# A change to a kernel

A Trainium2 kernel in raw Bass. Each change is traced through the code before it is run; then its result is given, and at the end why.

## The inputs

From the reference program:

~~~python
D_MODEL = 1024
BATCH = 1
SEQ = 1024
DEPTH = 1
DEC_BATCH = 8
DEC_SEQ = 1
PAST_LEN = 8192
PAGE_SIZE = 128
N_MEM = 256
D_MIX = D_MODEL
D_CONV = D_MIX // 2
D_GLA = D_MIX - D_CONV
CONV_W = 31
GLA_HEADS = 4
GLA_DK = D_GLA // 2 // GLA_HEADS
GLA_DV = D_GLA // GLA_HEADS
GLA_RANK = 16
GLA_TAU = 16.0
GLA_CHUNK = 16
XA_HEADS = 4
XA_HD = D_MODEL // XA_HEADS
D_FF = 4 * D_MODEL
EPS = 1e-6
D_IN = 2 * D_CONV + 2 * GLA_HEADS * GLA_DK + GLA_HEADS * GLA_DV + D_GLA + GLA_RANK
kernel_name = 'hybrid_conformer_gla_xattn_decoder_step'
_drawn_inputs = setup_inputs
def setup_inputs(seed: int = 0) -> dict:
    key = jax.random.key(seed)
    ks = jax.random.split(key, 32)
    f32 = jnp.float32
    def nrm(k, shape, scale):
        return scale * jax.random.normal(k, shape, f32)
    return {
        'x_prompt': nrm(ks[0], (BATCH, SEQ, D_MODEL), 1.0),
        'x_sample': nrm(ks[1], (DEC_BATCH, DEC_SEQ, D_MODEL), 1.0),
        'cache_conv': nrm(ks[2], (DEPTH, DEC_BATCH, CONV_W - 1, D_CONV), 0.5),
        'state_gla': nrm(ks[3], (DEPTH, DEC_BATCH, GLA_HEADS, GLA_DK, GLA_DV), 1.0),
        'cache_mem_k': nrm(ks[4], (DEPTH, DEC_BATCH, N_MEM, XA_HEADS, XA_HD), 1.0),
        'cache_mem_v': nrm(ks[5], (DEPTH, DEC_BATCH, N_MEM, XA_HEADS, XA_HD), 1.0),
        'mem_prompt': nrm(ks[6], (BATCH, N_MEM, D_MODEL), 1.0),
        'norm_mix_g': 1.0 + nrm(ks[7], (DEPTH, D_MODEL), 0.02),
        'w_in': nrm(ks[8], (DEPTH, D_MODEL, D_IN), D_MODEL ** -0.5),
        'w_alpha': nrm(ks[9], (DEPTH, GLA_RANK, GLA_HEADS * GLA_DK), GLA_RANK ** -0.5),
        'b_alpha': nrm(ks[10], (DEPTH, GLA_HEADS * GLA_DK), 0.1),
        'w_dw': nrm(ks[11], (DEPTH, CONV_W, D_CONV), CONV_W ** -0.5),
        'b_dw': nrm(ks[12], (DEPTH, D_CONV), 0.02),
        'conv_ln_g': 1.0 + nrm(ks[13], (DEPTH, D_CONV), 0.02),
        'conv_ln_b': nrm(ks[14], (DEPTH, D_CONV), 0.02),
        'gla_norm_g': 1.0 + nrm(ks[15], (DEPTH, GLA_DV), 0.02),
        'w_out': nrm(ks[16], (DEPTH, D_MIX, D_MODEL), D_MIX ** -0.5),
        'norm_xa_g': 1.0 + nrm(ks[17], (DEPTH, D_MODEL), 0.02),
        'mem_norm_g': 1.0 + nrm(ks[18], (DEPTH, D_MODEL), 0.02),
        'w_xq': nrm(ks[19], (DEPTH, D_MODEL, D_MODEL), D_MODEL ** -0.5),
        'w_xk': nrm(ks[20], (DEPTH, D_MODEL, D_MODEL), D_MODEL ** -0.5),
        'w_xv': nrm(ks[21], (DEPTH, D_MODEL, D_MODEL), D_MODEL ** -0.5),
        'w_xo': nrm(ks[22], (DEPTH, D_MODEL, D_MODEL), D_MODEL ** -0.5),
        'norm_ffn_g': 1.0 + nrm(ks[23], (DEPTH, D_MODEL), 0.02),
        'w_up': nrm(ks[24], (DEPTH, D_MODEL, D_FF), D_MODEL ** -0.5),
        'w_down': nrm(ks[25], (DEPTH, D_FF, D_MODEL), D_FF ** -0.5),
        'final_g': 1.0 + nrm(ks[26], (D_MODEL,), 0.02),
    }
def setup_inputs(seed=0):
    import zlib
    import numpy as np
    out = dict(_drawn_inputs(seed))
    spreads = {}
    factors = {'b_dw': 3.599,
     'conv_ln_g': 5.849,
     'conv_ln_b': 7.665,
     'gla_norm_g': 6.857,
     'norm_xa_g': 8.0,
     'mem_norm_g': 2.897,
     'norm_ffn_g': 3.363,
     'final_g': 2.745}
    for name, (base, spread) in spreads.items():
        noise = np.random.default_rng([zlib.crc32(name.encode()), seed]).standard_normal(out[name].shape)
        drawn = base * np.exp(spread * noise) if base else spread * noise
        out[name] = __import__('jax').numpy.asarray(drawn.astype(out[name].dtype))
    for name, factor in factors.items():
        out[name] = (out[name] * factor).astype(out[name].dtype)
    return out
~~~

## The kernel

This version passes the check below. Parts that the changes do not touch are left out, as marked.

~~~python
from contextlib import ExitStack
import concourse.bass as bass
from concourse import mybir
F32 = mybir.dt.float32
F32R = mybir.dt.float32r
I8 = mybir.dt.int8
ALU = mybir.AluOpType
ACT = mybir.ActivationFunctionType
AX = mybir.AxisListType.X
P = 128
D = 1024
KT = D // P
SEQ = 1024
NS = 8
T = NS + SEQ
NB = 3
CB = T // NB
MEM = 256
EPS = 1e-6
DC = 512
CT = DC // P
CW = 31
H = 4
DK = 64
DV = 128
RANK = 16
TAU = 16.0
C = 128
NC_ = SEQ // C
HD = 256
FG = 4
T_KV = 0
T_IN = 16
N_IN = 21
I_A, I_K, I_Q, I_V, I_R = 8, 9, 11, 13, 17
T_OUT = T_IN + N_IN
# ... lines 37 to 41 left out
N_TAPS = CT * CW
ORDER = [("kv", n) for n in range(4)]
for _i in range(12):
    ORDER += [("in", _i), ("kv", 4 + _i)]
ORDER += [("in", _i) for _i in range(12, N_IN)]
# ... lines 47 to 61 stand in the diff
MISC = {name: n for n, name in enumerate(name for p in sorted(AFTER) for name in AFTER[p])}
TAPS_DVE = [(m, w) for m in (0, 2, 3) for w in range(CW)]
TAPS_POOL = [(1, w) for w in range(CW)]
def taps_after(p):
    def upto(q):
        first, last = PLACE["in", 1] + 1, PLACE["in", 12]
# ... lines 68 to 74 left out
P_BDW, P_LNG, P_LNB, P_GLAG, P_BAL = 40, 44, 48, 52, 53
P_WDW = 55
NPAR = P_WDW + CT * CW
def build(nc, a, o):
    names = ExitStack()
    with names:
        base = (nc.sbuf_base + 31) // 32 * 32
        def at(name, offset, shape, dt=F32):
            return nc.alloc_sbuf_tensor_at(name, shape, dt, offset=base + offset)
        def sem(name):
            return names.enter_context(nc.semaphore(name))
        SPLIT = KT * 2 * T * 4
        a_op = at("a_op", 0, [P, KT, 2, T], F32R)
        o1 = SPLIT
        w_split = at("w_split", o1, [P, 2, 2, KT, P], F32R)
        o1 += 2 * 2 * KT * P * 4
        w_raw = at("w_raw", o1, [P, 2, KT, P])
# ... lines 92 to 98 left out
        tmp = at("tmp", o1, [P, 2, T])
# ... lines 100 to 102 left out
        ones = at("ones", o1 + 512, [P, P])
        par = at("par", o1 + 1024, [P, NPAR])
# ... lines 105 to 107 left out
        walpha = at("walpha", o2, [RANK, 2 * P])
        o2 += 1024
        small = at("small", o2, [P, 192])
# ... lines 111 to 118 left out
        o_q = o_y + CT * T * 4
# ... lines 120 to 125 left out
        conv_smp = at("conv_smp", o_cs, [P, CT, NS, CW])
        conv_y = at("conv_y", o_y, [P, CT, T])
        q_t = at("q_t", o_q, [P, 2, T])
        k_t = at("k_t", o_k, [P, 2, T])
        la = at("la", o_z, [P, 2, T])
        v_tok = at("v_tok", o_v, [P, NC_, DC])
        r_t = at("r_t", o_r, [P, H, T])
# ... lines 133 to 135 left out
        x_in = at("x_in", o_y, [P, KT, T])
# ... lines 137 to 141 left out
        msq = at("msq", o_z, [P, KT, MEM])
        sc_t = at("sc_t", o_u, [P, 2, NC_, 2, C])
# ... lines 144 to 150 stand in the diff
        kv = at("kv", ox, [P, 2, 2, 4, MEM], F32R)
        pt = at("pt", ox + 16384, [P, 2, 2, 512], F32R)
        ex = at("ex", ox + 24576, [P, NC_, MEM])
        qzs = at("qzs", o1, [P, KT, 320])
        pz = at("pz", o1 + KT * 320 * 4, [P, 2, H, 80])
        o_cache = o1 + KT * 320 * 4 + 2560
        NCS = 6
# ... lines 158 to 160 left out
        PS = [names.enter_context(nc.psum_tensor(f"ps{i}", [P, NB, 512], F32)) for i in range(2)]
        M = [names.enter_context(nc.psum_tensor(f"m{i}", [P, 512], F32)) for i in range(2)]
        x_part = [sem(f"x_part{i}") for i in range(4)]
# ... lines 164 to 167 left out
        conv_st, conv_lo, gla_lo = sem("conv_st"), sem("conv_lo"), sem("gla_lo")
        zero_s, qzero = sem("zero_s"), sem("qzero")
        goo_s = sem("goo_s")
        vsp, vb_in, smp_s = sem("vsp"), sem("vb_in"), sem("smp_s")
        kx_s2, xr = sem("kx_s2"), [sem("xr0"), sem("xr1")]
        par_in, x_in_s, wa_in, cs_in, st_in = (sem(n) for n in ("par_in", "x_in_s", "wa_in", "cs_in", "st_in"))
        consts, eps_s = sem("consts"), sem("eps_s")
        w_in = [sem("w_in0"), sem("w_in1")]
        w_hi, w_lo = sem("w_hi"), sem("w_lo")
        tile_done = sem("tile_done")
        ps_free = sem("ps_free")
        op_hi, op_lo = sem("op_hi"), sem("op_lo")
# ... lines 180 to 186 left out
        sig_s, u_s, silu_s = sem("sig_s"), sem("u_s"), sem("silu_s")
# ... lines 188 to 190 left out
        yn_s = sem("yn_s")
        lsub_s, lexp_s, lev_s, pp_s, sel_s = (sem(n) for n in ("lsub_s", "lexp_s", "lev_s", "pp_s", "sel_s"))
        qk_in_s, kx_s, qi_s, kt_s, ktr_s, kvp_s, dec_s, st_s, go_s, gor_s = (sem(n) for n in (
            "qk_in_s", "kx_s", "qi_s", "kt_s", "ktr_s", "kvp_s", "dec_s", "st_s", "go_s", "gor_s"))
        ks_s, ksr_s, vb_s, ov_s, stn_s, os_s, osr_s, sdec_s = (sem(n) for n in (
            "ks_s", "ksr_s", "vb_s", "ov_s", "stn_s", "os_s", "osr_s", "sdec_s"))
        gsq_s, gn_s, gnr_s, grs_s, gm_s = (sem(n) for n in ("gsq_s", "gn_s", "gnr_s", "grs_s", "gm_s"))
# ... lines 198 to 207 left out
        def cols(ap):
            return ap.rearrange("p (b c) -> p b c", b=NB)
        def pcols(i):
            return PS[i][:, :, 0:CB]
        def prompt(t2):
            return t2[:, :, NS:T]
        def o_cols(h):
            return small[:, 160:192].rearrange("p (a s b) -> p a s b", a=2, b=2)[:, h // 2, :, h % 2]
        NR = NC_ // 2
# ... lines 217 to 222 left out
        def wait_read(eng, name):
            _, b, n = misc(name)
            eng.wait_ge(misc_free[b], n + 1)
        def unit(u):
# ... lines 227 to 234 left out
        v_spill = nc.dram_tensor("v_spill", (NS, DC), F32, kind="Internal").ap()
        x_spill = nc.dram_tensor("x_spill", (P, KT, T), F32, kind="Internal").ap()
        block = names.enter_context(nc.Block())
        @block.sync
        def _(sp):
            sp.dma_start(m_raw[:, 0:4, :], a["mem"][:, 0:4, :]).then_inc(m_part[0], 16)
# ... lines 241 to 247 stand in the diff
            sp.dma_start(m_raw[:, 4:8, :], a["mem"][:, 4:8, :]).then_inc(m_part[1], 16)
            load_w(1, 1, False)
            for t in range(2, T_XO + 2):
                load_w(t, t % 2)
                for q in range(4):
                    if t == PLACE["kv", 2 * q + 1] + 4:
                        sp.wait_ge(ps_free, PLACE["kv", 2 * q + 1] + 1)
# ... lines 255 to 313 left out
        def _(gp):
            n = 0
            def link(ins):
                nonlocal n
                n += 1
                ins.then_inc(link_g, 1)
                gp.wait_ge(link_g, n)
# ... lines 321 to 329 left out
            for l, s in enumerate(LEVELS):
# ... lines 331 to 333 left out
                link(gp.affine_select(out=odd, in_=odd, compare_op=ALU.is_ge, fill=0.0,
                                      base=0, pattern=[[-2 * s, nb], [0, s]], channel_multiplier=1))
                link(gp.affine_select(out=odd, in_=odd, compare_op=ALU.is_ge, fill=0.0,
                                      base=s if s == 1 else s - 1, pattern=[[2 * s, nb], [0, s]], channel_multiplier=-1))
            link(gp.memset(keep[:, :], 1))
# ... lines 339 to 346 stand in the diff
                ee, eo = even_odd(tmp[:, pair, 0:SEQ], s)
                if u == 2:
                    gp.wait_ge(yn_s, CT)
                if u >= 4:
                    wait_full(gp, ("unit", u - 2, 1))
                if s == 1:
                    gp.tensor_tensor(ee, bo, be, ALU.subtract).then_inc(lsub_s, 1)
                    gp.memset(eo, 0.0).then_inc(lsub_s, 1)
# ... lines 355 to 360 left out
            for p in range(T_OUT):
                lo(p + 2, p % 2)
                for j in range(*taps_after(p)[1]):
                    m, w = TAPS_POOL[j]
                    gp.wait_ge(prod_s, j + 1)
                    if w == 0:
                        gp.engine_nop().then_inc(pool_tap, 1)
# ... lines 368 to 378 stand in the diff
                    if u >= 2 and u + 2 < N_UNITS:
                        level_sub(u + 2)
            for m in range(CT):
                gp.wait_ge(op_hi, 16 + m + 1)
                gp.tensor_tensor(a_op[:, m, 1, :], conv_y[:, m, :], a_op[:, m, 0, :].bitcast(F32), ALU.subtract).then_inc(conv_lo, 1)
            gp.wait_ge(dec_s, 2)
            gp.wait_ge(smp_s, 1)
            gp.wait_ge(vb_in, 64)
# ... lines 387 to 391 left out
            for pair in range(2):
                db = small[:, 16 + pair * NS:16 + (pair + 1) * NS].unsqueeze(2).broadcast_to([P, NS, DV])
                s3 = st_smp[:, pair, :].rearrange("p (s v) -> p s v", s=NS)
# ... lines 395 to 405 left out
        def _(act):
            n = 0
            def link(ins):
                nonlocal n
                n += 1
                ins.then_inc(link_a, 1)
                act.wait_ge(link_a, n)
            def w_high(t, slot, count=None):
                if isinstance(t, int) and t >= N_T:
                    return
                act.wait_ge(w_in[slot], ((t // 2) if isinstance(t, int) else count) * 16 + 16)
                if not isinstance(t, int) or t >= 2:
                    act.wait_ge(tile_done, t - 1)
                act.activation(w_split[:, slot, 0, :, :], w_raw[:, slot, :, :], ACT.Copy).then_inc(w_hi, 1)
            def norm(k, n_sums, width=None):
                blocks = [(b * CB, CB) for b in range(NB)] if width is None else [(0, width)]
                for j, (c0, w) in enumerate(blocks):
                    act.wait_ge(sum_s, n_sums + j + 1)
                    act.activation(rstd[:, c0:c0 + w], M[j % 2][:, 0:w], ACT.Ln, bias=small[:, 128:129],
                                   scale=1.0 / D).then_inc(sumr_s, 1)
# ... lines 426 to 442 stand in the diff
            w_high(1, 1)
            act.wait_ge(eps_s, 1)
            act.wait_ge(sum_s, 1)
            act.activation(m_rstd[:, :], M[0][:, 0:MEM], ACT.Ln, bias=small[:, 128:129], scale=1.0 / D).then_inc(sumr_s, 1)
            act.wait_ge(sumr_s, 1)
            act.activation(m_rstd[:, :], m_rstd[:, :], ACT.Exp, scale=-0.5).then_inc(rstd_s, 1)
            def square(src, dst_first, j, n0):
                if j == 0:
                    act.activation(acc[:, :], src, ACT.Square).then_inc(sq_s, 1)
                else:
                    if j >= 3:
                        act.wait_ge(acc_s, n0 + j - 1)
                    act.activation(tmp[:, j % 2, :], src, ACT.Square).then_inc(sq_s, 1)
            for k in range(KT):
                if k % 2 == 0:
# ... lines 458 to 466 stand in the diff
            def read(name, src, dst, **kw):
                bank, b, _ = misc(name)
                wait_full(act, name)
# ... lines 470 to 480 stand in the diff
                    m, w = TAPS_POOL[j]
                    tap = par[:, P_WDW + m * CW + w:P_WDW + m * CW + w + 1]
# ... lines 483 to 487 left out
                    if w == 0:
                        act.activation(conv_y[:, m, NS:T], conv_in[:, m, w:w + SEQ], ACT.Identity,
                                       bias=par[:, P_BDW + m:P_BDW + m + 1], scale=tap).then_inc(prod_s, 1)
# ... lines 491 to 501 left out
                for name in AFTER.get(p, ()):
# ... lines 503 to 514 left out
                    if name[0] == "mean":
                        j = name[1]
                        read(name, lambda b: b[:, 0:CB], tmp[:, 0, j * CB:(j + 1) * CB], scale=1.0 / DC)
                        if j == NB - 1:
                            for m in range(CT):
# ... lines 520 to 522 left out
                                dst = acc[:, :] if m == 0 else tmp[:, 1, :]
                                act.activation(dst, conv_y[:, m, :], ACT.Square).then_inc(lsq_s, 1)
                    if name[0] == "var":
# ... lines 526 to 528 left out
                        act.activation(tmp[:, 0, j * CB:(j + 1) * CB], bank[:, 0:CB], ACT.Ln,
                                       bias=small[:, 128:129], scale=1.0 / DC).then_inc(misc_free[b], 1)
                        if j == NB - 1:
                            wait_read(act, ("var", 1))
                            wait_read(act, ("var", 2))
                            act.activation(tmp[:, 0, :], tmp[:, 0, :], ACT.Exp, scale=-0.5).then_inc(lnr_s, 1)
                            level_exp(2)
                            level_exp(3)
                for u in UNITS_AFTER.get(p, ()):
# ... lines 538 to 555 stand in the diff
                act.activation(a_op[:, m, 0, :], conv_y[:, m, :], ACT.Copy).then_inc(op_hi, 1)
            for g in range(4):
                act.wait_ge(qi_s, 1)
                read(("kt", g), lambda b: b[:, :].rearrange("p (c a n) -> p c a n", c=2, a=2), k_in[:, 2 * g:2 * g + 2, :, :])
            for r in range(NR):
# ... lines 561 to 582 stand in the diff
                act.wait_ge(ps_free, t + 1)
                if gain is not None:
                    act.activation(b_op[:, m, 0, :], x_res[:, m, :], ACT.Copy,
                                   scale=par[:, gain + m:gain + m + 1]).then_inc(op_hi, 1)
                square(x_res[:, m, :], None, m, n_sq)
# ... lines 588 to 664 left out
                act.dma_start(o["y"][:, m, :], x_res[:, m, :]).then_inc(out_s, 16)
# ... lines 666 to 683 stand in the diff
            def no_wait(k):
                return None
            def sums(need, n_sums, width=None):
                pe.wait_ge(acc_s, need)
                for j, (c0, w) in enumerate(ALL if width is None else [(0, width)]):
# ... lines 689 to 696 left out
            def mv_turn(g):
                def ops(bank):
                    for j in range(2):
                        for mt in range(2):
                            last = pe.transpose(bank[:, (2 * mt + j) * P:(2 * mt + j + 1) * P],
# ... lines 702 to 742 left out
            for p in range(T_OUT):
# ... lines 744 to 755 left out
                for name in AFTER.get(p, ()):
# ... lines 757 to 768 left out
                    if name[0] == "var":
                        pe.wait_ge(lacc_s, CT)
                        channel_sum(*name)
                    if name[0] == "unit":
                        unit_scores(*name[1:])
# ... lines 774 to 781 stand in the diff
                    pe.wait_ge(st_s, 4 * (c - 1))
                for pair in range(2):
# ... lines 784 to 801 stand in the diff
                        last = pe.matmul(dst, v_tok[:, c, h * DV:(h + 1) * DV], sc_t[:, pair, c, par_, :], start=True, stop=(c == 0))
                        if c >= 1:
# ... lines 804 to 809 stand in the diff
                for pair in range(2):
                    for s in range(NS):
                        j = pair * NS + s
                        last = pe.matmul(bank[:, 2 * j:2 * j + 2], st_smp[:, pair, s * DV:(s + 1) * DV],
# ... lines 814 to 834 stand in the diff
                    tile_product(t, t % 2, b_op, ALL, wait_lo(16) if t == T_XQ else no_wait)
# ... lines 836 to 838 left out
            for h in range(H):
# ... lines 840 to 930 left out
        def _(dve):
            n = 0
            def link(ins):
                nonlocal n
                n += 1
                ins.then_inc(link_v, 1)
                dve.wait_ge(link_v, n)
            dve.memset(small[:, 128:129], EPS).then_inc(eps_s, 1)
            def low(dst, src, gain, hi, sem_, need):
                dve.wait_ge(sem_, need)
                if gain is None:
                    return dve.tensor_tensor(dst, src, hi.bitcast(F32), ALU.subtract)
                return dve.scalar_tensor_tensor(out=dst, in0=src, scalar=gain, in1=hi.bitcast(F32),
                                                op0=ALU.mult, op1=ALU.subtract)
# ... lines 945 to 949 left out
            def kv_evac(n):
                p = PLACE["kv", n]
                dve.wait_ge(tile_done, p + 1)
                if n == 0:
                    dve.wait_ge(rstd_s, 1)
                g = n // 2
                if n < 8:
                    dst = m_out[:, g % 2, n % 2, :]
                    if g >= 2 and n % 2 == 0:
                        dve.wait_ge(kvst, 16 * (g - 1))
                else:
                    dst = mvt[:, g % 2, n % 2, :]
                    if g >= 6 and n % 2 == 0:
                        wait_full(dve, ("mv", g - 6))
                dve.tensor_tensor(dst, PS[p % 2][:, 0, 0:MEM], m_rstd[:, :], ALU.mult).then_inc(ps_free, 1)
# ... lines 965 to 978 stand in the diff
                src = conv_in[:, m, w:w + SEQ]
                t_ = par[:, P_WDW + m * CW + w:P_WDW + m * CW + w + 1]
                if w == 0:
                    link(dve.tensor_scalar(dst, src, t_, par[:, P_BDW + m:P_BDW + m + 1], ALU.mult, ALU.add))
                else:
                    link(dve.scalar_tensor_tensor(out=dst, in0=src, scalar=t_, in1=dst, op0=ALU.mult, op1=ALU.add))
            def level_mul(u):
# ... lines 986 to 996 left out
                for par_ in range(2):
                    rows = slice(DK * par_, DK * (par_ + 1))
                    s_ = max(s, 1)
                    dst = qz[u % 2][rows, :].rearrange("p (c a n s) -> p c a n s", c=NC_, a=2, s=s_)[:, :, par_, :, :]
# ... lines 1001 to 1006 left out
            def level_select(u, g):
# ... lines 1008 to 1010 left out
                wait_full(dve, ("unit", u, g))
                dst = sc_t[:, pair, 4 * g:4 * g + 4, :, :].rearrange("p c a (n e s) -> p (c a) n e s", e=2, s=s_)
                e = 0 if l == 0 else 1
                mk = even_odd(mask[:, l, :], s_)[e].unsqueeze(1).broadcast_to([P, 8, C // (2 * s_), s_])
# ... lines 1015 to 1020 stand in the diff
                    dve.wait_ge(tile_done, p + 1)
                    if i == 0:
                        dve.wait_ge(rstd_s, 2)
                        link(dve.memset(conv_in[:, :, 0:CW - 1], 0.0))
# ... lines 1025 to 1045 left out
                    elif i < I_R:
# ... lines 1047 to 1053 left out
                        dve.tensor_tensor(cols(r_t[:, 2 + m % 2, :]), ps, cols(rstd[:, :]), ALU.mult).then_inc(ps_free, 1)
                    else:
                        if i == I_R:
                            dve.wait_ge(pool_tap, CW)
                        if i >= I_R + 2:
                            wait_full(dve, ("v", 3, 2))
# ... lines 1060 to 1065 stand in the diff
                        bank, bk, _ = misc(("z", j))
                        wait_full(dve, ("z", j))
                        dve.tensor_scalar(la[:, pair, b * CB:(b + 1) * CB], bank[:, 0:CB],
                                          par[:, P_BAL + pair:P_BAL + pair + 1], None, ALU.add).then_inc(misc_free[bk], 1)
                if kind == "in" and i == I_Q:
# ... lines 1071 to 1076 left out
                if kind == "in" and i == I_V:
                    link(dve.tensor_copy(small[:, 64:80].rearrange("p (a s) -> p a s", a=2), k_t[:, :, 0:NS]))
                    link(dve.memset(small[:, 80:112], 0.0))
                    for par_ in range(2):
                        rows = slice(DK * par_, DK * (par_ + 1))
                        dst = small[rows, 80:112].rearrange("p (a s b) -> p a s b", a=2, b=2)[:, :, :, par_]
# ... lines 1083 to 1100 stand in the diff
                        dve.tensor_tensor(conv_y[:, m, :], conv_y[:, m, :], tmp[:, 0, :], ALU.subtract).then_inc(mean_s, 1)
                    for m in range(CT):
                        dve.wait_ge(lsq_s, m + 1)
                        if m == 0:
                            dve.engine_nop().then_inc(lacc_s, 1)
# ... lines 1106 to 1112 stand in the diff
                    dve.wait_ge(conv_st, 32)
                    for u in range(2):
                        link(dve.memset(qz[u][:, :], 0.0) if u else dve.memset(qz[0], 0.0))
                    level_mul(0)
                for u in UNITS_AFTER.get(p, ()):
# ... lines 1118 to 1120 left out
                    if u + 1 < N_UNITS and u != 0:
                        level_mul(u + 1)
# ... lines 1123 to 1138 stand in the diff
                    kvp = PS[0][p0:p0 + DK, c % 2, h * DV:(h + 1) * DV]
                    if c == 0:
                        dve.tensor_copy(state[p0:p0 + DK, 0, pair, :], kvp).then_inc(st_s, 1)
                    else:
                        if h == 0:
                            dve.wait_ge(st_s, H * c)
                            dve.wait_ge(dec_s, 1)
# ... lines 1146 to 1170 stand in the diff
                if gain is not None:
                    low(b_op[:, m, 1, :], x_res[:, m, :], par[:, gain + m:gain + m + 1], b_op[:, m, 0, :],
                        op_hi, n_op + m + 1).then_inc(op_lo, 1)
# ... lines 1174 to 1282 left out
def kernel(x_prompt, x_sample, cache_conv, state_gla, cache_mem_k, cache_mem_v, mem_prompt, norm_mix_g, w_in,
# ... lines 1284 to 1309 left out
    par = np.concatenate([feat(mem_norm_g[0]), feat(norm_mix_g[0]), feat(norm_xa_g[0]), feat(norm_ffn_g[0]),
                          feat(final_g), feat(b_dw[0]), feat(conv_ln_g[0]), feat(conv_ln_b[0]),
                          feat(gla_norm_g[0]), feat(b_alpha[0]), wdw], axis=1)
# ... lines 1313 to 1329 left out
    ins = {k: nc.dram_tensor(f"in_{k}", v.shape, F32, kind="ExternalInput").ap() for k, v in arrays.items()}
# ... lines 1331 to 1342 left out
~~~

## The check

Each version is built for the chip and then run in the instruction-level simulator with its race detector on. The run must end, and the outputs must be finite and agree with the reference within bounds. A version can fail by a data race, a semaphore race, a deadlock, NaN or inf, wrong values, a read of memory that it has not written, or a refusal by the build. The simulator fills memory that was never written with NaN and refuses most reads of bytes that still belong to an earlier tile.

## Change 1, to the kernel above

~~~diff
--- before.py
+++ after.py
@@ -47,15 +47,16 @@
 PLACE = {what: t for t, what in enumerate(ORDER)}
 assert len(ORDER) == T_OUT
 N_UNITS = 2 * (len(LEVELS) + 1)
-UNITS_AFTER = {PLACE["in", 17]: range(0, 3), PLACE["in", 18]: range(3, 7), PLACE["in", 19]: range(7, N_UNITS)}
+UNITS_AFTER = {PLACE["in", 16]: range(0, 3), PLACE["in", 17]: range(3, 7), PLACE["in", 18]: range(7, 11),
+               PLACE["in", 19]: range(11, N_UNITS)}
 AFTER = {}
 for _g in range(4):
     AFTER.setdefault(PLACE["kv", 9 + 2 * _g] + 1, []).append(("mv", _g))
 AFTER.setdefault(PLACE["in", I_K], []).extend(("z", j) for j in range(2 * NB))
 for _m in range(4):
     AFTER.setdefault(PLACE["in", I_V + _m + 1], []).extend(("v", _m, g) for g in range(3))
-AFTER[PLACE["in", I_V + 2]].extend(("mean", b) for b in range(NB))
-AFTER[PLACE["in", I_V + 3]].extend(("var", b) for b in range(NB))
+AFTER[PLACE["in", I_V + 1]].extend(("mean", b) for b in range(NB))
+AFTER[PLACE["in", I_V + 2]].extend(("var", b) for b in range(NB))
 for _p, _us in UNITS_AFTER.items():
     AFTER.setdefault(_p, []).extend(("unit", u, g) for u in _us for g in range(2))
 AFTER[T_OUT - 1] = [("kt", g) for g in range(4)] + [("smp", 0)]
@@ -144,7 +145,8 @@
         qz = [acc[:, 0:SEQ], at("qz1", o_cs, [P, SEQ])]
         k_in = at("k_in", o_k, [P, NC_, 2, P])
         state = at("state", o_z, [P, NC_, 2, DV])
-        sq_t = at("sq_t", o_q, [P, H, T])
+        sq_t = at("sq_t", (KT - 2) * 2 * T * 4, [P, H, T])
+        lnv = at("lnv", o_q, [P, H, T])
         st_smp = tmp[:, :, 0:SEQ]
         vb = [acc[:, 0:NS * DV], at("vb1", o_cs, [P, NS * DV])]
         ox = o1 + SPLIT
@@ -241,7 +243,7 @@
             sp.dma_start(par[:, :], a["par"]).then_inc(par_in, 16)
             def load_w(t, slot, wait=True):
                 if wait:
-                    sp.wait_ge(w_lo, t - 1)
+                    sp.wait_ge(w_lo, t * 2 - 2)
                 src = WT[t] if isinstance(t, int) else WT[bass.ds(t, 1)].rearrange("a p k n -> (a p) k n")
                 sp.dma_start(w_raw[:, slot, :, :], src).then_inc(w_in[slot], 16)
             load_w(0, 0, False)
@@ -339,8 +341,10 @@
             gp.memset(keep[:, :].rearrange("p (c n) -> p c n", n=C)[:, :, 0:1], 0).then_inc(consts, 1)
             def lo(t, slot):
                 gp.wait_ge(w_hi, t + 1)
-                gp.tensor_tensor(w_split[:, slot, 1, :, :], w_raw[:, slot, :, :],
-                                 w_split[:, slot, 0, :, :].bitcast(F32), ALU.subtract).then_inc(w_lo, 1)
+                for k in (0, KT // 2):
+                    part = slice(k, k + KT // 2)
+                    gp.tensor_tensor(w_split[:, slot, 1, part, :], w_raw[:, slot, part, :],
+                                     w_split[:, slot, 0, part, :].bitcast(F32), ALU.subtract).then_inc(w_lo, 1)
             def level_sub(u):
                 l, pair, s = unit(u)
                 be, bo = even_odd(la[:, pair, NS:T], s)
@@ -368,11 +372,11 @@
                     else:
                         gp.wait_ge(pool_tap, j)
                         gp.tensor_tensor(conv_y[:, m, NS:T], conv_y[:, m, NS:T], prod[:, j % 2, 0:SEQ], ALU.add).then_inc(pool_tap, 1)
-                if p == PLACE["in", I_V + 1]:
+                if p == PLACE["in", I_V]:
                     gp.wait_ge(dve_tap, 1)
                     gp.wait_ge(conv_st, 32)
                     gp.memset(sc_t[:, :, :, :, :], 0.0).then_inc(zero_s, 1)
-                if p == PLACE["in", I_V + 3]:
+                if p == PLACE["in", I_V + 2]:
                     level_sub(2)
                     level_sub(3)
                 for u in UNITS_AFTER.get(p, ()):
@@ -426,17 +430,19 @@
                 act.wait_ge(sumr_s, n_sums + len(blocks))
                 w = blocks[-1][0] + blocks[-1][1]
                 act.activation(rstd[:, 0:w], rstd[:, 0:w], ACT.Exp, scale=-0.5).then_inc(rstd_s, 1)
-            act.dma_start(x_in[:, 0:2, :], a["x"][:, 0:2, :]).then_inc(x_part[0], 16)
-            for i in range(1, 4):
+            def load_x(i):
                 act.dma_start(x_in[:, 2 * i:2 * i + 2, :], a["x"][:, 2 * i:2 * i + 2, :]).then_inc(x_part[i], 16)
-            act.dma_start(walpha[:, :], a["w_alpha"]).then_inc(wa_in, 16)
-            act.dma_start(conv_smp[:, :, :, :], a["conv_cache"]).then_inc(cs_in, 16)
             act.wait_ge(par_in, 16)
+            load_x(0)
             for k in range(KT):
                 if k % 4 == 0:
                     act.wait_ge(m_part[k // 4], 16)
                 if k == 4:
                     w_high(0, 0)
+                    for i in range(1, 4):
+                        load_x(i)
+                    act.dma_start(walpha[:, :], a["w_alpha"]).then_inc(wa_in, 16)
+                    act.dma_start(conv_smp[:, :, :, :], a["conv_cache"]).then_inc(cs_in, 16)
                 act.activation(m_op[:, k, 0, :], m_raw[:, k, :], ACT.Copy,
                                scale=par[:, G_MEM + k:G_MEM + k + 1]).then_inc(op_hi, 1)
             act.activation(msq[:, :, :], m_raw[:, :, :], ACT.Square).then_inc(sq_s, 1)
@@ -458,9 +464,10 @@
                     act.wait_ge(x_part[k // 2], 16)
                 act.activation(a_op[:, k, 0, :], x_in[:, k, :], ACT.Copy,
                                scale=par[:, G_MIX + k:G_MIX + k + 1]).then_inc(op_hi, 1)
-                square(x_in[:, k, :], None, k, 1)
                 if k % 2 == 1:
                     w_high(2 + k // 2, (k // 2) % 2)
+            for k in range(KT):
+                square(x_in[:, k, :], None, k, 1)
             def level_exp(u):
                 act.wait_ge(lsub_s, 2 * (u - 1))
                 act.activation(tmp[:, u % 2, 0:SEQ], tmp[:, u % 2, 0:SEQ], ACT.Exp, scale=1.0 / TAU).then_inc(lexp_s, 1)
@@ -470,11 +477,21 @@
                 act.activation(dst, src(bank), ACT.Copy, **kw).then_inc(misc_free[b], 1)
             for p in range(T_OUT):
                 kind, i = ORDER[p]
+                if p == T_OUT - 1:
+                    act.wait_ge(kx_s, 1)
+                    act.activation(tmp[:, :, 0:SEQ], tmp[:, :, 0:SEQ], ACT.Exp, scale=1.0 / TAU).then_inc(kx_s2, 1)
+                    last = prompt(la).rearrange("p a (c n) -> p a c n", n=C)[:, :, :, C - 1]
+                    act.activation(small[:, 0:16].rearrange("p (a c) -> p a c", a=2), last, ACT.Exp,
+                                   scale=1.0 / TAU).then_inc(dec_s, 1)
+                    act.activation(small[:, 16:32].rearrange("p (a s) -> p a s", a=2), la[:, :, 0:NS], ACT.Exp,
+                                   scale=1.0 / TAU).then_inc(dec_s, 1)
+                    act.wait_ge(dec_s, 2)
+                    act.activation(prompt(la), prompt(la), ACT.Exp, scale=1.0 / TAU).then_inc(kx_s2, 1)
                 if p >= 4:
+                    w_high(p + 2, p % 2)
                     if kind == "in" and i < 8 and i % 2 == 1:
                         act.wait_ge(ps_free, p + 1)
                         act.activation(tmp[:, 1, :], tmp[:, 1, :], ACT.Sigmoid).then_inc(sig_s, 1)
-                    w_high(p + 2, p % 2)
                     if p == 4:
                         norm(1, 1)
                 for j in range(*taps_after(p)[1]):
@@ -538,18 +555,10 @@
                     if u >= 2 and u + 2 < N_UNITS:
                         level_exp(u + 2)
                 if p == PLACE["in", I_R]:
+                    act.wait_ge(yn_s, CT)
                     for m in range(CT):
                         act.activation(conv_y[:, m, :], conv_y[:, m, :], ACT.Silu, bias=par[:, P_LNB + m:P_LNB + m + 1],
                                        scale=par[:, P_LNG + m:P_LNG + m + 1]).then_inc(ysil_s, 1)
-            act.wait_ge(kx_s, 1)
-            act.activation(tmp[:, :, 0:SEQ], tmp[:, :, 0:SEQ], ACT.Exp, scale=1.0 / TAU).then_inc(kx_s2, 1)
-            last = prompt(la).rearrange("p a (c n) -> p a c n", n=C)[:, :, :, C - 1]
-            act.activation(small[:, 0:16].rearrange("p (a c) -> p a c", a=2), last, ACT.Exp,
-                           scale=1.0 / TAU).then_inc(dec_s, 1)
-            act.activation(small[:, 16:32].rearrange("p (a s) -> p a s", a=2), la[:, :, 0:NS], ACT.Exp,
-                           scale=1.0 / TAU).then_inc(dec_s, 1)
-            act.wait_ge(dec_s, 2)
-            act.activation(prompt(la), prompt(la), ACT.Exp, scale=1.0 / TAU).then_inc(kx_s2, 1)
             act.wait_ge(tile_done, T_OUT)
             for m in range(CT):
                 act.wait_ge(ysil_s, m + 1)
@@ -561,22 +570,29 @@
                 act.wait_ge(go_s, r + 1)
                 act.activation(sc_t[:, :, 2 * r:2 * r + 2, 1, :], go_bank[r % 2][1][:, :].rearrange(
                     "p (c a n) -> p a c n", c=2, a=2), ACT.Copy).then_inc(goo_s, 1)
-            act.wait_ge(gor_s, NR)
-            act.wait_ge(goo_s, NR)
-            for h in range(H):
-                act.activation(sq_t[:, h, NS:T].rearrange("p (c n) -> p c n", n=C), sc_t[:, h // 2, :, h % 2, :],
-                               ACT.Square).then_inc(gsq_s, 1)
+                act.wait_ge(goo_s, r + 1)
+                act.wait_ge(gor_s, r + 1)
+                for pair in range(2):
+                    dst = sq_t[:, 2 * pair:2 * pair + 2, NS + 2 * C * r:NS + 2 * C * (r + 1)]
+                    act.activation(dst.rearrange("p b (c n) -> p c b n", n=C), sc_t[:, pair, 2 * r:2 * r + 2, :, :],
+                                   ACT.Square).then_inc(gsq_s, 1)
             act.wait_ge(osr_s, 1)
             for h in range(H):
                 act.activation(sq_t[:, h, 0:NS], o_cols(h), ACT.Square).then_inc(gsq_s, 1)
             for h in range(H):
-                act.wait_ge(gn_s, h + 1)
-                act.activation(cols(sq_t[:, h, :]), PS[0][:, :, 0:CB], ACT.Ln, bias=small[:, 128:129],
-                               scale=1.0 / DV).then_inc(gnr_s, 1)
-                act.wait_ge(gnr_s, h + 1)
-                act.activation(sq_t[:, h, :], sq_t[:, h, :], ACT.Exp, scale=-0.5).then_inc(grs_s, 1)
+                for j in range(NB):
+                    n_ = NB * h + j
+                    act.wait_ge(gn_s, n_ + 1)
+                    act.activation(lnv[:, h, j * CB:(j + 1) * CB], M[n_ % 2][:, 0:CB], ACT.Ln, bias=small[:, 128:129],
+                                   scale=1.0 / DV).then_inc(gnr_s, 1)
+            act.wait_ge(gn_s, NB * H)
+            for h in range(H):
+                act.wait_ge(gnr_s, NB * (h + 1))
+                act.activation(sq_t[:, h, :], lnv[:, h, :], ACT.Exp, scale=-0.5).then_inc(grs_s, 1)
             for h in range(H):
                 act.wait_ge(gm_s, 3 * (h + 1))
+                if h >= 2:
+                    act.wait_ge(gla_lo, h - 1 if h == 2 else h)
                 act.activation(a_op[:, CT + h, 0, :], sq_t[:, h, :], ACT.Copy).then_inc(op_hi, 1)
             act.wait_ge(gst, 32)
             def residual_tile(t, m, gain, n_op, n_sq):
@@ -666,18 +682,20 @@
             act.wait_ge(out_s, 16 * KT)
         @block.tensor
         def _(pe):
-            def tile_product(t, slot, src, blocks, k_wait):
-                pe.wait_ge(w_lo, t + 1)
-                if not isinstance(t, int) or t >= 2:
-                    pe.wait_ge(ps_free, t - 1)
+            def tile_product(t, slot, src, blocks, k_wait, ks=range(KT)):
                 ps = PS[slot]
-                for k in range(KT):
+                for k in ks:
+                    if k == 0 and (not isinstance(t, int) or t >= 2):
+                        pe.wait_ge(ps_free, t - 1)
+                    if k % (KT // 2) == 0:
+                        pe.wait_ge(w_lo, t * 2 + (1 + k // (KT // 2)))
                     k_wait(k)
                     for j, (wp, xp) in enumerate(((0, 0), (0, 1), (1, 0))):
                         for b, (c0, w) in enumerate(blocks):
                             last = pe.matmul(ps[:, b, 0:w], w_split[:, slot, wp, k, :], src[:, k, xp, c0:c0 + w],
                                              start=(k == 0 and j == 0), stop=(k == KT - 1 and j == 2))
-                last.then_inc(tile_done, 1)
+                if ks[-1] == KT - 1:
+                    last.then_inc(tile_done, 1)
             ALL = [(b * CB, CB) for b in range(NB)]
             def wait_lo(n0):
                 return lambda k: pe.wait_ge(op_lo, n0 + k + 1)
@@ -774,8 +792,7 @@
             pe.wait_ge(qi_s, 1)
             for g in range(4):
                 key_turn(g)
-            pe.wait_ge(ps_free, T_OUT)
-            for c in range(NC_):
+            def chunk_sum(c):
                 if c % 2 == 0:
                     wait_read(pe, ("kt", c // 2))
                 if c >= 2:
@@ -784,18 +801,16 @@
                     last = pe.matmul(PS[0][:, c % 2, pair * 256:(pair + 1) * 256], k_in[:, c, pair, :],
                                      v_tok[:, c, pair * 256:(pair + 1) * 256], start=True, stop=True)
                 last.then_inc(kvp_s, 1)
-            wait_read(pe, ("unit", N_UNITS - 1, 0))
-            wait_read(pe, ("unit", N_UNITS - 1, 1))
-            pe.wait_ge(qi_s, 2)
-            for r in range(NR):
-                pe.wait_ge(st_s, 4 * (2 * r + 1) if r else 4 * NC_ - 4 * 6)
-                if r == 1:
-                    pe.wait_ge(st_s, 4 * NC_)
+            def outputs(r):
+                if r >= 1:
+                    pe.wait_ge(st_s, 4 * (2 * r + 1))
                 if r >= 2:
                     pe.wait_ge(gor_s, r - 1)
                     pe.wait_ge(goo_s, r - 1)
                 for j in range(4):
                     c, pair = 2 * r + j // 2, j % 2
+                    if r == 0 and c == 1:
+                        pe.wait_ge(st_s, 4)
                     for par_ in range(2):
                         h, p0 = 2 * pair + par_, DK * par_
                         dst = go_bank[r % 2][par_][:, j * C:(j + 1) * C]
@@ -804,6 +819,22 @@
                             last = pe.matmul(dst, state[p0:p0 + DK, c - 1, pair, :],
                                              q_t[p0:p0 + DK, pair, NS + C * c:NS + C * (c + 1)], start=False, stop=True)
                 last.then_inc(go_s, 1)
+            pe.wait_ge(ps_free, T_OUT)
+            for g in range(2):
+                wait_read(pe, ("unit", N_UNITS - 1, g))
+            for c in range(4):
+                chunk_sum(c)
+            pe.wait_ge(qi_s, 2)
+            for r in range(NR):
+                outputs(r)
+                for c in (2 * r + 4, 2 * r + 5):
+                    if c < NC_:
+                        chunk_sum(c)
+            def wait_conv(k):
+                pe.wait_ge(conv_lo, k + 1)
+            pe.wait_ge(gor_s, NR)
+            pe.wait_ge(goo_s, NR)
+            tile_product(T_OUT, T_OUT % 2, a_op, ALL, wait_conv, range(0, CT))
             pe.wait_ge(stn_s, 2)
             pe.wait_ge(smp_s, 1)
             def sample_out(bank):
@@ -814,21 +845,21 @@
                                          small[:, 80 + 2 * j:82 + 2 * j], start=True, stop=True)
                 return last
             fill(("smp", 0), sample_out)
-            for h in range(H):
-                pe.wait_ge(gsq_s, H + h + 1)
-                if h >= 1:
-                    pe.wait_ge(gnr_s, h)
-                for j in range(NB):
-                    last = pe.matmul(PS[0][:, j, 0:CB], ones[:, :], sq_t[:, h, j * CB:(j + 1) * CB], start=True, stop=True)
-                last.then_inc(gn_s, 1)
-            def wait_mix(k):
-                if k < CT:
-                    pe.wait_ge(conv_lo, k + 1)
-                else:
-                    pe.wait_ge(gla_lo, k - CT + 1)
-            for m in range(KT):
+            pe.wait_ge(gsq_s, 2 * NR + H)
+            pe.wait_ge(osr_s, 1)
+            for n_ in range(H * NB):
+                h, j = divmod(n_, NB)
+                if n_ >= 2:
+                    pe.wait_ge(gnr_s, n_ - 1)
+                pe.matmul(M[n_ % 2][:, 0:CB], ones[:, :], sq_t[:, h, j * CB:(j + 1) * CB], start=True, stop=True).then_inc(gn_s, 1)
+            def wait_gla(k):
+                pe.wait_ge(gla_lo, k - CT + 1)
+            tile_product(T_OUT + 1, (T_OUT + 1) % 2, a_op, ALL, no_wait, range(0, CT))
+            for t in (T_OUT, T_OUT + 1):
+                tile_product(t, t % 2, a_op, ALL, wait_gla, range(CT, KT))
+            for m in range(2, KT):
                 t = T_OUT + m
-                tile_product(t, t % 2, a_op, ALL, wait_mix if m == 0 else no_wait)
+                tile_product(t, t % 2, a_op, ALL, no_wait)
             def q_tiles(h):
                 for j in range(2):
                     t = T_XQ + 2 * h + j
@@ -965,14 +996,15 @@
             for k in range(KT):
                 low(a_op[:, k, 1, :], x_in[:, k, :], par[:, G_MIX + k:G_MIX + k + 1], a_op[:, k, 0, :],
                     op_hi, 8 + k + 1).then_inc(op_lo, 1)
+                if k % 2 == 0:
+                    kv_evac(k // 2)
+            for k in range(KT):
                 dve.wait_ge(sq_s, 1 + k + 1)
                 if k == 0:
                     dve.engine_nop().then_inc(acc_s, 1)
                 else:
                     dve.wait_ge(acc_s, 1 + k)
                     dve.tensor_tensor(acc[:, :], acc[:, :], tmp[:, k % 2, :], ALU.add).then_inc(acc_s, 1)
-                if k % 2 == 0:
-                    kv_evac(k // 2)
             def tap(j):
                 m, w = TAPS_DVE[j]
                 dst = conv_y[:, m, NS:T]
@@ -1015,6 +1047,16 @@
                 dve.copy_predicated(dst[:, :, :, e, :], mk, bank[:, :].rearrange("p (x n s) -> p x n s", x=8, s=s_)).then_inc(misc_free[b], 1)
             for p in range(4, T_OUT):
                 kind, i = ORDER[p]
+                if p == T_OUT - 1:
+                    b4 = prompt(la).rearrange("p a (c n) -> p a c n", n=C)
+                    endb = b4[:, :, :, C - 1:C].broadcast_to([P, 2, NC_, C])
+                    kx = tmp[:, :, 0:SEQ]
+                    dve.tensor_tensor(kx.rearrange("p a (c n) -> p a c n", n=C), endb, b4, ALU.subtract).then_inc(kx_s, 1)
+                    dve.wait_ge(kx_s2, 1)
+                    dve.tensor_tensor(kx, kx, prompt(k_t), ALU.mult).then_inc(qi_s, 1)
+                    dve.wait_ge(kx_s2, 2)
+                    dve.tensor_tensor(prompt(q_t), prompt(q_t), prompt(la), ALU.mult).then_inc(qi_s, 1)
+                    dve.wait_ge(qi_s, 2)
                 if kind == "kv":
                     kv_evac(i)
                 else:
@@ -1060,6 +1102,13 @@
                         dve.tensor_tensor(cols(r_t[:, i - I_R, :]), ps, cols(rstd[:, :]), ALU.mult).then_inc(ps_free, 1)
                 for j in range(*taps_after(p)[0]):
                     tap(j)
+                if kind == "in" and i == 7:
+                    for m in range(CT):
+                        wd = par[:, P_WDW + m * CW:P_WDW + (m + 1) * CW].unsqueeze(1).broadcast_to([P, NS, CW])
+                        pr = tmp[:, 0, 0:NS * CW].rearrange("p (s w) -> p s w", s=NS)
+                        link(dve.tensor_tensor(pr, conv_smp[:, m, :, :], wd, ALU.mult))
+                        link(dve.tensor_reduce(conv_y[:, m, 0:NS], pr, AX, ALU.add))
+                        link(dve.tensor_scalar(conv_y[:, m, 0:NS], conv_y[:, m, 0:NS], par[:, P_BDW + m:P_BDW + m + 1], None, ALU.add))
                 if kind == "in" and i == I_K:
                     for j in range(2 * NB):
                         pair, b = divmod(j, NB)
@@ -1083,18 +1132,12 @@
                         link(dve.tensor_copy(dst, q_t[rows, :, 0:NS]))
                     dve.engine_nop().then_inc(smp_s, 1)
                     dve.engine_nop().then_inc(dve_tap, 1)
-                    for m in range(CT):
-                        wd = par[:, P_WDW + m * CW:P_WDW + (m + 1) * CW].unsqueeze(1).broadcast_to([P, NS, CW])
-                        pr = tmp[:, 0, 0:NS * CW].rearrange("p (s w) -> p s w", s=NS)
-                        link(dve.tensor_tensor(pr, conv_smp[:, m, :, :], wd, ALU.mult))
-                        link(dve.tensor_reduce(conv_y[:, m, 0:NS], pr, AX, ALU.add))
-                        link(dve.tensor_scalar(conv_y[:, m, 0:NS], conv_y[:, m, 0:NS], par[:, P_BDW + m:P_BDW + m + 1], None, ALU.add))
-                if kind == "in" and i == I_V + 1:
+                if kind == "in" and i == I_V:
                     dve.wait_ge(pool_tap, CW)
                     link(dve.tensor_tensor(acc[:, :], conv_y[:, 0, :], conv_y[:, 1, :], ALU.add))
                     link(dve.tensor_tensor(acc[:, :], acc[:, :], conv_y[:, 2, :], ALU.add))
                     dve.tensor_tensor(acc[:, :], acc[:, :], conv_y[:, 3, :], ALU.add).then_inc(y_s, 1)
-                if kind == "in" and i == I_V + 2:
+                if kind == "in" and i == I_V + 1:
                     for b in range(NB):
                         wait_read(dve, ("mean", b))
                     for m in range(CT):
@@ -1106,7 +1149,7 @@
                         else:
                             dve.wait_ge(lacc_s, m)
                             dve.tensor_tensor(acc[:, :], acc[:, :], tmp[:, 1, :], ALU.add).then_inc(lacc_s, 1)
-                if kind == "in" and i == I_V + 3:
+                if kind == "in" and i == I_V + 2:
                     dve.wait_ge(lnr_s, 1)
                     for m in range(CT):
                         dve.tensor_tensor(conv_y[:, m, :], conv_y[:, m, :], tmp[:, 0, :], ALU.mult).then_inc(yn_s, 1)
@@ -1123,16 +1166,7 @@
                     elif u == 0:
                         level_mul(1)
                     level_select(u, 1)
-            b4 = prompt(la).rearrange("p a (c n) -> p a c n", n=C)
-            endb = b4[:, :, :, C - 1:C].broadcast_to([P, 2, NC_, C])
-            kx = tmp[:, :, 0:SEQ]
-            dve.tensor_tensor(kx.rearrange("p a (c n) -> p a c n", n=C), endb, b4, ALU.subtract).then_inc(kx_s, 1)
-            dve.wait_ge(kx_s2, 1)
-            dve.tensor_tensor(kx, kx, prompt(k_t), ALU.mult).then_inc(qi_s, 1)
-            dve.wait_ge(kx_s2, 2)
-            dve.tensor_tensor(prompt(q_t), prompt(q_t), prompt(la), ALU.mult).then_inc(qi_s, 1)
-            dve.wait_ge(qi_s, 2)
-            for c in range(NC_):
+            def state_after(c):
                 dve.wait_ge(kvp_s, c + 1)
                 for h in range(H):
                     p0, pair = DK * (h % 2), h // 2
@@ -1146,25 +1180,33 @@
                         dve.scalar_tensor_tensor(out=state[p0:p0 + DK, c, pair, :], in0=state[p0:p0 + DK, c - 1, pair, :],
                                                  scalar=small[p0:p0 + DK, pair * NC_ + c:pair * NC_ + c + 1], in1=kvp,
                                                  op0=ALU.mult, op1=ALU.add).then_inc(st_s, 1)
+            for c in range(4):
+                state_after(c)
             for r in range(NR):
                 dve.wait_ge(go_s, r + 1)
                 dve.tensor_copy(sc_t[:, :, 2 * r:2 * r + 2, 0, :], go_bank[r % 2][0][:, :].rearrange(
                     "p (c a n) -> p a c n", c=2, a=2)).then_inc(gor_s, 1)
+                for c in (2 * r + 4, 2 * r + 5):
+                    if c < NC_:
+                        state_after(c)
             bank, b, _ = misc(("smp", 0))
             wait_full(dve, ("smp", 0))
             dve.tensor_copy(small[:, 160:192], bank[:, 0:32]).then_inc(osr_s, 1)
-            for h in range(H):
-                dve.wait_ge(grs_s, h + 1)
-                dve.wait_ge(osr_s, 1)
-                s3 = sq_t[:, h, NS:T].rearrange("p (c n) -> p c n", n=C)
-                dve.tensor_tensor(s3, s3, sc_t[:, h // 2, :, h % 2, :], ALU.mult).then_inc(gm_s, 1)
-                dve.tensor_tensor(sq_t[:, h, 0:NS], sq_t[:, h, 0:NS], o_cols(h), ALU.mult).then_inc(gm_s, 1)
-                dve.wait_ge(silu_s, h + 1)
-                dve.wait_ge(gm_s, 3 * h + 2)
-                dve.scalar_tensor_tensor(out=sq_t[:, h, :], in0=sq_t[:, h, :], scalar=par[:, P_GLAG:P_GLAG + 1],
-                                         in1=r_t[:, h, :], op0=ALU.mult, op1=ALU.mult).then_inc(gm_s, 1)
-            for h in range(H):
-                low(a_op[:, CT + h, 1, :], sq_t[:, h, :], None, a_op[:, CT + h, 0, :], op_hi, 20 + h + 1).then_inc(gla_lo, 1)
+            for h in range(H + 1):
+                if h < H:
+                    dve.wait_ge(grs_s, h + 1)
+                    dve.wait_ge(osr_s, 1)
+                    s3 = sq_t[:, h, NS:T].rearrange("p (c n) -> p c n", n=C)
+                    dve.tensor_tensor(s3, s3, sc_t[:, h // 2, :, h % 2, :], ALU.mult).then_inc(gm_s, 1)
+                    dve.tensor_tensor(sq_t[:, h, 0:NS], sq_t[:, h, 0:NS], o_cols(h), ALU.mult).then_inc(gm_s, 1)
+                    dve.wait_ge(silu_s, h + 1)
+                    dve.wait_ge(gm_s, 3 * h + 2)
+                    dve.scalar_tensor_tensor(out=sq_t[:, h, :], in0=sq_t[:, h, :], scalar=par[:, P_GLAG:P_GLAG + 1],
+                                             in1=r_t[:, h, :], op0=ALU.mult, op1=ALU.mult).then_inc(gm_s, 1)
+                if h >= 1:
+                    if h == 3:
+                        dve.wait_ge(gla_lo, 2)
+                    low(a_op[:, CT + h - 1, 1, :], sq_t[:, h - 1, :], None, a_op[:, CT + h - 1, 0, :], op_hi, 20 + h).then_inc(gla_lo, 1)
             def residual_tile(t, m, gain, n_op, n_sq):
                 dve.wait_ge(tile_done, t + 1)
                 dve.tensor_tensor(cols(x_res[:, m, :]), cols(x_res[:, m, :]), pcols(t % 2), ALU.add).then_inc(ps_free, 1)
~~~

### Trace

1. The hunks, in order:
- `UNITS_AFTER`/`AFTER`: units over in 16..19, mean after in 14, var after in 15.
- `sq_t` moves onto `a_op` k=6,7; new `lnv` at `o_q`.
- `load_w`: `w_lo` counts 2 per tile; `lo` in two halves.
- Pool triggers one tile earlier.
- ACT start: x loads after `par_in`; squares in their own loop.
- ACT and DVE kx/decay blocks move to the top of p=36; `w_high` goes before the sigmoid.
- ACT: squares per r, Ln from `M` into `lnv`, `gla_lo` waits.
- PE: split `tile_product`, interleaved `chunk_sum`/`outputs`, T_OUT products in halves.
- DVE: accumulation loop split, sample conv at i=7, LN steps earlier, `state_after` interleaved, lows folded into the gating loop.

2. Counts of `w_lo`. Tile t adds 2. PE waits `t * 2 + (1 + k // (KT // 2))`: tile 0 gives 1 at k=0 and 2 at k=4; tile 37 gives 75 and 76. Each half covers exactly its k's. Reload of a raw slot for t=2 waits 2, meaning tile 0 is fully split; for t=36 it waits 70, tiles 0..34. Both halves read `w_raw` only after `w_hi`, so a reload is also behind the high copy.

3. Startup: can the later squares deadlock? `w_high(5)` at k=7 waits `tile_done` 4, now before any square. Does PE place the x sums before tile 3? Those lines are left out, but in the old DVE loop `kv_evac(3)` ran at k=6 with `tile_done` 4, ahead of accumulation k=7, so tile 3 already had to precede the sums. Tile 3 needs `ps_free` 2, from `kv_evac(1)` at k=2; that needs `tile_done` 2, `low` and `rstd_s` 1. No cycle. Square j waits `acc_s` j for j>=3, which is accumulation j-2, the last reader of `tmp[:, j % 2]`. For j=7 this is 7, from accumulation 5, and DVE reaches it on its own loop.

4. Sample conv at i=7. It reads `conv_smp`, writes `tmp[:, 0, 0:248]` and `conv_y[:, m, 0:8]`. The taps of p come first and each `link` waits for completion, so DVE's earlier writes have landed. Pool's and ACT's taps write only `NS:T`. `conv_y` overlays `x_in`, whose squares DVE has waited out (`sq_s` 9) before p=4. The writer of the last `conv_smp` column and the `cs_in` wait are in lines left out (1025 to 1045).

5. LN chain. At in 13 DVE waits `pool_tap` CW; Pool's last tap is at in 13 too, ahead of its `dve_tap` wait, so Pool can get there. `y_s` feeds mean at in 14. At in 15 ACT finishes `lnr_s`, then `level_exp(2)` waits `lsub_s` 2; Pool's `level_sub(2)` waits `yn_s`, which DVE gives after `lnr_s`. A chain, not a ring. `acc` becomes `qz[0]` by a memset behind `lnr_s`, after the var sums. ACT's Silu gains `act.wait_ge(yn_s, CT)`. `sc_t` zeroing still waits `dve_tap` and `conv_st`.

6. The p=36 block. All units end at p=35, and DVE's last `level_select` waits for PE's last unit, so `tmp`, `q_t` and `la` have no outstanding unit reader. ACT: `kx_s` 1, exp of tmp, decays, `dec_s` 2, exp of la. DVE waits `kx_s2` 1, then 2, then `qi_s` 2. ACT delays `w_high(38)`, but PE tile 36 uses weights already split and `ps_free` 35. DVE then evacuates tile 36. No cycle; `state` may overwrite `la` since `qi_s` 2 closes its readers.

7. Chunk and output interleave, C=128, NC_=8, NR=4. PE issues chunks 0..3 (chunk 2 waits `st_s` 4, chunk 3 waits 8), outputs(0) with `st_s` 4, chunks 4 (12), 5 (16), outputs(1) (12), chunks 6 (20), 7 (24), outputs(2) (20, `gor_s` 1), outputs(3) (28, `gor_s` 2). DVE: states 0..3, evac 0, states 4 and 5, evac 1, states 6 and 7, evacs 2, 3. Chunk 6 needs state 4, which follows evac 0, which needs only `go_s` 1. Every wait is reachable. `outputs(r)` needs states up to 2r: 4(2r+1), correct.

8. Which banks are `go_bank`? The definition is left out. The old code had `if r == 1: pe.wait_ge(st_s, 4 * NC_)`, now dropped, which raises the question whether row 1 lies in `PS[0][:, 0:2]`, where chunk sums live. If it did, outputs(1) would write banks 0 and 1 while chunks 4 and 5 are being read, a conflict. PS[1] (three banks) plus `PS[0][:, 2]` make exactly four banks with no overlap, and then the old wait was only conservative. Likewise, `M` as row 0 would meet the unread `kt` turns 2 and 3, since only kt 0 and 1 are awaited before outputs(0). The printed lines do not settle it; this remains the chief doubt.

9. T_OUT product. T_OUT=37, slot 1, after `gor_s` and `goo_s` 4, so output banks are read. T_OUT+1=38 goes to PS[0]; chunk 7's read precedes DVE's `gor_s` 4 in its FIFO. `start` fires only at k=0, the halves continue the same banks, and the norm sums between them use `M`, so no zero region is cleared: the Trainium skill's PSUM page limits the clearing to the bank and quadrants written. `ps_free` 36 and 37 hold. `tile_done` increments only in the second halves, in order 37 then 38. `w_high(38)` needs `tile_done` 37, given by tile 36.

10. Norm sums. `gsq_s` reaches 2·4+4=12, the awaited value. Sum n waits `gnr_s` n-1: n=2 waits 1 (bank 0 read), n=11 waits 10. `osr_s` frees the sample bank. `lnv` overlays `q_t` and `k_in`, both read by PE before `gn_s` 1. Exp into `sq_t` waits `gn_s` 12, so no square is lost, and `gnr_s` 3(h+1) covers `lnv`.

11. `sq_t` on `a_op`: sq 0, 1, 2, 3 are a_op (6,hi), (6,lo), (7,hi), (7,lo). First square comes after `tile_done` 37, so input tiles no longer read k=6,7. Copy h=2 overwrites sq 0: it waits `gla_lo` 1, low 0 done. Low 2 overwrites sq 1: DVE waits `gla_lo` 2 at h=3, and `op_hi` 23 covers ACT's read of sq 1. Copy h=3 overwrites sq 2: waits `gla_lo` 3, low 2 done. Low 3 runs on the same bytes, element for element, after `op_hi` 24. Cycle? Low 2 needs copy 2 only, copy 3 needs low 2, low 3 needs copy 3. Gating of sq 3 precedes low 2 in program order and needs only `grs_s` 4 and `silu_s` 4. It drains.

12. Squares per r: `sc_t[:, pair, 2r:2r+2]` is [P,2,2,128], destination rearranged to the same; `h = 2 * pair + b` matches later use. Both `goo_s` and `gor_s` r+1 are awaited.

13. Weighing: every printed count closes. The riskiest new access is the overlay of `sq_t` on `a_op`, closed by `act.wait_ge(gla_lo, h - 1 if h == 2 else h)` and `dve.wait_ge(gla_lo, 2)`. What remains is the unseen bank map of step 8; were it to overlap, a PSUM race would come first. The forecast is a pass.

Verdict before the run: it passes the check (chance of passing: 75 in 100).

### Result

The version passed the check.

## Why change 1 passed

A near version failed with a data race:

~~~text
PsumBankConflict: PSUM bank conflict (core 0): PE WRITE(ps1) and the earlier DVE READ(ps1) both use PSUM bank 3, partitions 0-31, and nothing orders them: the earlier instruction is DVE instruction #326 and engine PE is only synchronized with DVE instructions through #321.
Prior Instruction I-8136 : DVE TensorCopy wait:S[go_s]>=3 out=[dt.float32@sc_t_83_set+1024:[[4096, 128], [2048, 2], [256, 2], [1, 128]]] in=[dt.float32@ps1_set:[[1536, 128], [128, 2], [256, 2], [1, 128]]]  update:S[gor_s]++1
[cut]
~~~

From that version to this one:

~~~diff
--- before.py
+++ after.py
@@ -833,4 +833,6 @@
             def wait_conv(k):
                 pe.wait_ge(conv_lo, k + 1)
+            pe.wait_ge(gor_s, NR)
+            pe.wait_ge(goo_s, NR)
             tile_product(T_OUT, T_OUT % 2, a_op, ALL, wait_conv, range(0, CT))
             pe.wait_ge(stn_s, 2)
@@ -845,5 +847,5 @@
             fill(("smp", 0), sample_out)
             pe.wait_ge(gsq_s, 2 * NR + H)
-            wait_read(pe, ("smp", 0))
+            pe.wait_ge(osr_s, 1)
             for n_ in range(H * NB):
                 h, j = divmod(n_, NB)
~~~

The likeliest place to break was the early mixing product. `tile_product(T_OUT, T_OUT % 2, a_op, ALL, wait_conv, range(0, CT))` has t=37, so it writes `PS[1]`. The near version's message shows a DVE evacuation waiting `go_s`>=3, which is r=2, and reading `ps1` from its first bank (PSUM bank 3). Hence `go_bank[0][0]` is bank 0 of `PS[1]`.

Without the differing lines, PE's last wait on those evacuations is `pe.wait_ge(gor_s, r - 1)` at r=3, a value of 2. It covers r=0 and r=1. The other waits from `outputs(3)` to the product's first matmul concern `st_s`, `goo_s`, `ps_free`, `w_lo` and `conv_lo`, and none covers the r=2 copy. PE is ordered only through DVE #321, likely the last state update of chunk 6 (`st_s` 28), while the copy is #326. The message, as cut here, does not show the PE instruction; it is likely this product's first matmul.

`pe.wait_ge(gor_s, NR)` and `pe.wait_ge(goo_s, NR)` require all four DVE and all four ACT evacuations first.

In the kernel before the change, the product followed the norm sums; those needed `gsq_s`, which ACT gave only after `act.wait_ge(gor_s, NR)`.

The deciding rule, stated in the message and on the Trainium skill's PSUM page, is that two engines on one bank and quadrant need an ordering.

On a chip. No chip run of this version is shown, and a pass in the simulator leaves that open.

The trace in hindsight. The deciding step is 9: "slot 1, after `gor_s` and `goo_s` 4, so output banks are read." It names the two waits that the near version lacks ahead of this product.

Step 8 left open which banks `go_bank` holds, since its definition is left out. The near message fixes one of them, `go_bank[0][0]` in bank 0 of `PS[1]`. The pass shows that the simulator found no conflict in the remaining banks; it does not print their map.

Steps 3, 4 and 5 rest partly on left-out lines: PE's place for the x sums, the `cs_in` wait and the tap ranges. So does step 10, for the place of `o_k` beside `o_q`.

To carry over. When a product is moved earlier on PE into a PSUM tensor that also held other results, check that PE itself waits for the last evacuation by each reading engine, because the move may drop an ordering that came only through a chain of later waits.
